# A change to a kernel

A Trainium2 kernel in Tile. Each change is traced through the code before it is run; then its result is given, and at the end why.

## The inputs

From the reference program:

~~~python
D_MODEL = 1024
BATCH = 1
SEQ = 1024
DEPTH = 1
GRID_W = 64
CTX_LEN = 256
EPS = 1e-6
SSD_HEADS = 16
SSD_HEAD_DIM = 64
SSD_INNER = SSD_HEADS * SSD_HEAD_DIM
SSD_GROUPS = 2
SSD_HPG = SSD_HEADS // SSD_GROUPS
SSD_STATE = 128
SSD_CONV = 3
SSD_CHUNK = 128
BC_WIDTH = SSD_GROUPS * SSD_STATE
XBC_WIDTH = SSD_INNER + 2 * BC_WIDTH
DA_HEADS = 4
DA_QK_DIM = 64
DA_V_DIM = 2 * DA_QK_DIM
DA_INNER = DA_HEADS * DA_V_DIM
Q_BLOCK = 128
ROPE_BASE = 10000.0
ROPE_AXIS_DIM = DA_QK_DIM // 2
MIX_WIDTH = SSD_INNER + DA_INNER
SPLITS = (SSD_INNER,
          SSD_INNER + XBC_WIDTH,
          SSD_INNER + XBC_WIDTH + 2 * SSD_HEADS,
          SSD_INNER + XBC_WIDTH + 2 * SSD_HEADS + DA_INNER,
          SSD_INNER + XBC_WIDTH + 2 * SSD_HEADS + 2 * DA_INNER)
IN_WIDTH = SPLITS[-1] + DA_INNER
D_FF = 2816
FFN_CONV = 3
kernel_name = 'hybrid_ssd_diffattn_dit_block'
F32 = jnp.float32
_first_inputs = setup_inputs
~~~

The reference program's inputs, by name, type and shape:

~~~text
x: float32 [1, 1024, 1024]
c: float32 [1, 1024]
ctx: float32 [1, 256, 1024]
c_ctx: float32 [1024]
w_mod: float32 [1, 1024, 6144]
b_mod: float32 [1, 6144]
norm1_g: float32 [1, 1024]
w_in: float32 [1, 1024, 4128]
conv_w: float32 [1, 3, 1536]
conv_b: float32 [1, 1536]
a_log: float32 [1, 2, 16]
dt_bias: float32 [1, 2, 16]
d_skip: float32 [1, 2, 16]
ssd_norm_g: float32 [1, 1024]
lam_q1: float32 [1, 64]
lam_k1: float32 [1, 64]
lam_q2: float32 [1, 64]
lam_k2: float32 [1, 64]
subln_g: float32 [1, 128]
w_out: float32 [1, 1536, 1024]
norm2_g: float32 [1, 1024]
w_up: float32 [1, 1024, 5632]
ffn_conv_w: float32 [1, 3, 2816]
ffn_conv_b: float32 [1, 2816]
w_down: float32 [1, 2816, 1024]
final_g: float32 [1024]
~~~

## The kernel

This version passes the check below. Parts that the changes do not touch are left out, as marked.

~~~python
import math
from contextlib import ExitStack
import numpy as np
import concourse.bass as bass
import concourse.tile as tile
from concourse import mybir
F32 = mybir.dt.float32
F32R = mybir.dt.float32r
AF = mybir.ActivationFunctionType
ALU = mybir.AluOpType
AX = mybir.AxisListType
PSUM = bass.MemoryType.PSUM
DRAM = bass.MemoryType.DRAM
P = 128
D = 1024
KT = D // P
SEQ = 1024
CTX = 256
TOK = SEQ + CTX
NT = TOK // P
CT = CTX // P
NL = SEQ // P
NH = 16
HD = 64
INNER = 1024
NG = 2
NS = 128
DA_H = 4
QK = 64
VD = 128
FF = 2816
NJ = FF // P
EPS = 1e-6
LAM_INIT = 0.8 - 0.6 * math.exp(-0.3 * 0)
GRID_W = 64
A_FILL = 0.9
FIRST_GAP = 12.0
S_BUFS = 6
Y_STEP0 = 4
B_FILL = 1.0
U_X, U_B, U_C, U_Z, U_Q, U_K = 0, 8, 10, 12, 20, 24
def r32(ap):
    return ap.bitcast(F32)
class Prog:
    def __init__(self, tc, io, dbg=None):
        self.tc, self.nc, self.io, self.dbg = tc, tc.nc, io, dbg or {}
        self.pin = False
    def pool(self, es, name, bufs=1, side="left", space=None):
        kw = dict(name=name, bufs=bufs, reuse_waits="tile")
        if space is not None:
            kw["space"] = space
        if space is None:
            kw["side"] = side
        if space is DRAM:
            kw.pop("reuse_waits")
        return es.enter_context(self.tc.tile_pool(**kw))
    def stat_pool(self, es, name, bufs):
        p = self.pool(es, name, bufs, space=PSUM)
        return lambda n: p.tile([P, 512], F32, tag="st", name=n)
    def split(self, hi, lo, src, lo_eng=None):
        nc = self.nc
        nc.scalar.copy(hi, src)
        (lo_eng or nc.vector).tensor_tensor(out=lo, in0=src, in1=hi, op=ALU.subtract)
    def load_w(self, src, kt=KT, w=P, gain=None):
        nc, wp = self.nc, self.wp
        raw = wp.tile([P, kt, w], F32, tag="raw", bufs=self.w_raw, name="w_raw")
        hi = wp.tile([P, kt, w], F32R, tag="hi", bufs=self.w_split, name="w_hi")
        lo = wp.tile([P, kt, w], F32R, tag="lo", bufs=self.w_split, name="w_lo")
        nc.sync.dma_start(raw, src)
        if gain is not None:
            nc.gpsimd.tensor_tensor(out=raw, in0=raw, in1=gain.unsqueeze(2).broadcast_to([P, kt, w]), op=ALU.mult)
        self.split(hi, lo, raw, nc.gpsimd)
        return hi, lo
    def pe(self, ins):
        if self.pin:
            self.tc.keep_in_program_order(ins)
        return ins
    def mm(self, out, lhsT, rhs, start=True, stop=True):
        self.pe(self.nc.tensor.matmul(out, lhsT=lhsT, rhs=rhs, start=start, stop=stop))
    def mm3(self, out, lhs, rhs, first, last):
        self.mm(out, lhs[0], rhs[0], first, False)
        self.mm(out, lhs[1], rhs[0], False, False)
        self.mm(out, lhs[0], rhs[1], False, last)
    def dense(self, out, w, xhi, xlo, t0, n):
        kt = w[0].shape[1]
        for k in range(kt):
            self.mm3(out, (w[0][:, k, :], w[1][:, k, :]),
                     (xhi[:, k, t0:t0 + n], xlo[:, k, t0:t0 + n]), k == 0, k == kt - 1)
    def col_sums(self, sp, pp, src):
        *_, part = self.col_sum_steps(sp, pp, src, len(src))
        return part
    def col_sum_steps(self, sp, pp, src, n):
        nc = self.nc
        for i, s in enumerate(src):
            m = s.shape[-1]
            sq = sp.tile([P, 512], F32, name="sq", bufs=self.sq_bufs)
            nc.scalar.activation(sq[:, :m], s, AF.Square)
            yield
            if i == 0:
# ... lines 100 to 103 left out
        part = sp.tile([P, 512], F32, name="part", bufs=1)
        nc.scalar.copy(part[:, :m], ps[:, :m])
        yield part[:, :m]
    def col_rstd(self, sp, pp, part, n_feat, s0=None):
        nc = self.nc
        nb = part.shape[-1] // P
        ps = pp("cr_ps")
# ... lines 111 to 114 left out
        rs = sp.tile([P, 4, w], F32, name="rcol", bufs=2)
# ... lines 116 to 126 left out
    def bcast_cols(self, sp, pp, rs, h):
        nc = self.nc
        dg = sp.tile([P, 4, P], F32, name="dg", bufs=self.dg_bufs)
        nb = rs.shape[1]
        for b in range(nb):
            nc.vector.tensor_scalar_mul(dg[:, b, :], self.ident, rs[:, b, h:h + 1])
        ps = pp("bc_ps")
        ps = ps[:, :nb * P]
        self.mm(ps, self.ones, dg[:, :nb, :].rearrange("p b t -> p (b t)"))
        return ps
    def rstd_steps(self, sp, pp, src, n, n_feat, out=None):
        for part in self.col_sum_steps(sp, pp, src, n):
            yield
        rs = self.col_rstd(sp, pp, part, n_feat)
        yield
        bc = self.bcast_cols(sp, pp, rs, 0)
        if out is None:
            out = sp.tile([P, 512], F32, name="rs", bufs=2)
        out = out[:, :bc.shape[-1]]
        self.nc.scalar.copy(out, bc)
        yield out
    def token_rstd(self, sp, pp, src, n_feat):
        *_, out = self.rstd_steps(sp, pp, src, len(src), n_feat)
        return out
    def build(self):
        with ExitStack() as es:
            self.consts(es)
            hw, att, ssd = ExitStack(), ExitStack(), ExitStack()
            self.startup(hw)
            self.wp = self.pool(hw, "wp", side="right")
            with ExitStack() as e:
                self.inproj(e)
            e_pm, e_pa = ExitStack(), ExitStack()
            self.pm = self.pool(e_pm, "pm", 3, space=PSUM)
            self.pa = self.pool(e_pa, "pa", 2, space=PSUM)
            self.pin = True
            at = self.attention(att)
            z = self.zproj(hw)
            self.run(at, z, A_FILL, False)
            hw.close()
            sd = self.ssd(ssd)
            self.run(at, sd, B_FILL, True)
            self.pin = False
            att.close()
            e_pa.close()
            def ssd_rest():
                for _ in sd:
                    pass
                ssd.close()
            with ExitStack() as e:
                self.mixffn(e, ssd_rest, e_pm)
    def run(self, at, filler, fill, drain):
        debt = 0.0
        for tile_no, gap in at:
            debt += fill * gap
            while debt > 0:
                cost = next(filler, None)
                if cost is None:
                    if not drain:
                        return
                    break
                debt -= cost
    def consts(self, es):
        nc, io = self.nc, self.io
        cp = self.cp = self.pool(es, "cp")
        self.dp = self.pool(es, "dp", space=DRAM)
        self.w_raw, self.w_split = 2, 3
        self.sq_bufs = self.dg_bufs = 2
        def ld(name, shape, src=None, eng=None):
            t = cp.tile(shape, F32, name="c_" + name)
            (eng or nc.gpsimd).dma_start(t, io[name] if src is None else src)
            return t
        self.cc = cp.tile([P, KT, 2], F32, name="cc")
        nc.scalar.dma_start(self.cc[:, :, 0], io["c_col"])
        nc.scalar.dma_start(self.cc[:, :, 1], io["cctx_col"])
        self.masks = ld("masks", [P, 3, P], eng=nc.scalar)
        self.ident, self.tri_f, self.tri_b = (self.masks[:, i, :] for i in range(3))
        self.ones = cp.tile([P, P], F32, name="ones")
        nc.vector.memset(self.ones, 1.0)
        self.gsel = cp.tile([P, 4], F32, name="gsel")
        nc.vector.tensor_reduce(out=self.gsel, in_=self.ident.rearrange("p (g r) -> p g r", r=32), axis=AX.X, op=ALU.add)
        nc.vector.tensor_scalar_mul(self.gsel, self.gsel, 1.0 / 32)
        self.eps = cp.tile([P, 1], F32, name="eps")
        nc.vector.memset(self.eps, EPS)
        self.inv32 = cp.tile([P, 2], F32, name="inv32")
# ... lines 212 to 219 left out
        self.subg = ld("subg", [P, 1])
        self.fcw = ld("fcw", [P, 3, NJ])
        self.fcb = ld("fcb", [P, NJ])
        bc = lambda n: io[n].broadcast_to([P, 32])
        alog = ld("alog", [P, 32], bc("alog"))
        self.dtb = ld("dtb", [P, 32], bc("dtb"))
        dsk = ld("dskp", [P, 2, KT])
        lamv = cp.tile([P, 4, QK], F32, name="lamv")
        for i, n in enumerate(("lq1", "lk1", "lq2", "lk2")):
            nc.gpsimd.dma_start(lamv[:, i, :], io[n].broadcast_to([P, QK]))
        for t in (self.convw, self.convb, self.gs):
            nc.vector.tensor_scalar_mul(t, t, 0.5)
        self.aneg = cp.tile([P, 32], F32, name="aneg")
        nc.scalar.activation(self.aneg, alog, AF.Exp)
        nc.vector.tensor_scalar_mul(self.aneg, self.aneg, -1.0)
        self.dsum = cp.tile([P, KT], F32, name="dsum")
        nc.vector.tensor_add(self.dsum, dsk[:, 0, :], dsk[:, 1, :])
        self.subg8 = cp.tile([P, 1], F32, name="subg8")
        nc.vector.tensor_scalar_mul(self.subg8, self.subg, 1.0 - LAM_INIT)
        lj = cp.tile([P, 2, QK], F32, name="lj")
        ls = cp.tile([P, 2], F32, name="ls")
# ... lines 241 to 244 left out
        self.nlam = cp.tile([P, 1], F32, name="nlam")
        nc.vector.tensor_sub(self.nlam, ls[:, 1:2], ls[:, 0:1])
        nc.vector.tensor_scalar_add(self.nlam, self.nlam, -LAM_INIT)
        self.sc = cp.tile([P, KT, 2], F32, name="sc")
        nc.scalar.activation(self.sc, self.cc, AF.Silu)
        self.s0 = cp.tile([P, NL, DA_H], F32, name="s0")
        self.modc = cp.tile([P, 2, 16], F32, name="modc")
        self.modl = cp.tile([P, 32], F32, name="modl")
        self.amod = cp.tile([P, 2, KT], F32, name="amod")
        self.vd = self.dp.tile([DA_H, 2, P, NT, VD], F32R, name="vd")
        self.qd = self.dp.tile([2, 4, 2, 2, 32, SEQ], F32R, name="qd")
        self.kd = self.dp.tile([2, 4, 2, 2, 32, TOK], F32R, name="kd")
        self.xtok = self.dp.tile([NT, P, INNER], F32, name="xtok")
        self.btok = self.dp.tile([NT, P, NG * NS], F32, name="btok")
        self.bt = self.dp.tile([NG, P, SEQ], F32, name="bt")
        self.ct = self.dp.tile([NG, P, SEQ], F32, name="ct")
        self.xs = self.dp.tile([KT, P, SEQ], F32, name="xs")
        self.zt = self.dp.tile([KT, P, SEQ], F32, name="zt")
        self.gd = self.dp.tile([NL, NG, P, 8, P], F32, name="gd")
        self.hbd = self.dp.tile([NT, P, INNER], F32, name="hbd")
        self.yd = self.dp.tile([KT, P, SEQ], F32, name="yd")
        self.od = self.dp.tile([DA_H, P, SEQ], F32, name="od")
        self.x1d = self.dp.tile([KT, P, SEQ], F32, name="x1d")
        self.gf_d = self.dp.tile([NJ, P, SEQ], F32, name="gf_d")
        self.atd = self.dp.tile([2, P, P], F32, name="atd")
        self.ead = self.dp.tile([2, P, P], F32, name="ead")
    def startup(self, es):
        nc, io = self.nc, self.io
        self.hlp = self.pool(es, "hl", side="right")
        hl = self.hl = [self.hlp.tile([P, KT, SEQ], F32R, name=f"hl{i}") for i in range(2)]
        self.hc_es = ExitStack()
        hcp = self.pool(self.hc_es, "hc")
        hc = self.hc = [hcp.tile([P, KT, CTX], F32R, name=f"hc{i}") for i in range(2)]
        self.vw_es = ExitStack()
        self.vwp, self.vws = self.pool(self.vw_es, "vwp"), []
        with ExitStack() as e:
            sp = self.pool(e, "st", 2, side="right")
            pp = self.pool(e, "stp", 1, space=PSUM)
            p2 = self.stat_pool(e, "stq", 2)
            xc = sp.tile([P, KT, CTX], F32, bufs=1, name="xc")
            nc.sync.dma_start(xc, io["ctxT"])
            xl = sp.tile([P, KT, SEQ], F32, bufs=1, name="xl")
            for t in range(2):
                for k in range(0, KT, 4):
                    sl = (slice(None), slice(k, k + 4), slice(t * 512, (t + 1) * 512))
                    nc.sync.dma_start(xl[sl], io["xT"][sl])
            parts = ((1, xc, hc, 0, CTX), (0, xl, hl, 0, 512), (0, xl, hl, 512, 512))
            def mod(g):
                pm = pp.tile([P, 256], F32, name="pm")
                nc.vector.memset(pm, 0.0)
                for k in range(KT):
                    wm = sp.tile([P, D], F32, bufs=4, name="wm")
                    nc.sync.dma_start(wm, io["wmA"][g, k])
                    for j in range(4):
                        nc.tensor.matmul(pm[32 * j:32 * j + 2, :], lhsT=self.sc[:, k, :],
                                         rhs=wm[:, j * 256:(j + 1) * 256], start=k == 0, stop=k == KT - 1,
                                         tile_position=(0, 32 * j))
                msb = sp.tile([P, 256], F32, bufs=1, name="msb")
                nc.vector.tensor_copy(msb, pm)
                pt = pp.tile([P, 2, P], F32, name="pt")
# ... lines 305 to 316 left out
            def normed(x, t0, n):
                rs = self.token_rstd(sp, p2, [x[:, k, t0:t0 + n] for k in range(KT)], D)
                for k in range(KT):
                    xs = x[:, k, t0:t0 + n]
                    (nc.gpsimd if k % 3 == 2 else nc.vector).tensor_tensor(out=xs, in0=xs, in1=rs, op=ALU.mult)
            def modulated(g):
                for v, x, (hi, lo), t0, n in parts:
                    for k in range(4 * g, 4 * g + 4):
                        xa = x[:, k, t0:t0 + n]
                        nc.vector.tensor_scalar(out=xa, in0=xa, scalar1=self.amod[:, v, k:k + 1],
                                                scalar2=self.modc[:, v, k:k + 1], op0=ALU.mult, op1=ALU.add)
                        self.split(hi[:, k, t0:t0 + n], lo[:, k, t0:t0 + n], xa, nc.gpsimd if k % 2 else nc.vector)
# ... lines 329 to 335 left out
    def load_v(self, half):
        nc = self.nc
        raw = self.vwp.tile([P, KT, 272], F32, name="vraw", bufs=1)
        w = [self.vwp.tile([P, KT, 272], F32R, name=f"vw{i}", bufs=2) for i in range(2)]
        nc.sync.dma_start(raw, self.io["wV"][half])
        self.split(w[0], w[1], raw, nc.gpsimd)
        self.vws.append(w)
        return w
    def mod_rest(self, mp, scb, c):
        nc = self.nc
        wt = mp.tile([P, D], F32, bufs=2, name="wt")
        nc.sync.dma_start(wt, self.io["wmB"][c])
        jk = mp.tile([P, D], F32, bufs=1, name="jk")
        nc.vector.scalar_tensor_tensor(out=jk, in0=wt, scalar=1.0, in1=scb, op0=ALU.mult, op1=ALU.mult,
                                       accum_out=self.modl[:, c:c + 1])
    def decay_prep(self, gp, c, g):
        nc = self.nc
        i, r0 = c + CT, c * NH + g * 8
        R = gp.tile([P, 2, 8, P], F32, name="R", bufs=2)
# ... lines 355 to 367 left out
    def inproj(self, es):
        nc, io, dp = self.nc, self.io, self.dp
        hl, hc = self.hl, self.hc
        es.callback(self.hc_es.close)
        with ExitStack() as e:
            mod_i = iter(range(32))
            def unit(u, ctx=True):
                w = self.load_w(io["wU"][u])
                pl = pp.tile([P, SEQ], F32, tag="lat", name="lat")
                pc = None
                if ctx:
                    pc = pp.tile([P, 512], F32, tag="sm", name="pc")
                    self.dense(pc[:, :CTX], w, *hc, 0, CTX)
                for t in range(2):
                    self.dense(pl[:, t * 512:(t + 1) * 512], w, *hl, t * 512, 512)
                return pc, pl
            dtt = self.dtt = self.cp.tile([P, 2, NT, NH], F32, name="dtt")
            with ExitStack() as e2:
# ... lines 386 to 388 left out
                scb = mp.tile([P, D], F32, name="scb")
                nc.gpsimd.dma_start(scb, io["c_row"].broadcast_to([P, D]))
                nc.scalar.activation(scb, scb, AF.Silu)
                for half in range(2):
                    whi, wlo = self.vws[half] if half < len(self.vws) else self.load_v(half)
                    vst = [vw.tile([P, NT, 256], F32R, name=f"vst{i}") for i in range(2)]
                    for i in range(NT):
                        h = hc if i < CT else hl
                        t0 = (i if i < CT else i - CT) * P
                        pv = vps.tile([P, 512], F32, name="pv")
                        for k in range(KT):
                            self.mm3(pv[:, :272], (h[0][:, k, t0:t0 + P], h[1][:, k, t0:t0 + P]),
                                     (whi[:, k, :], wlo[:, k, :]), k == 0, k == KT - 1)
                        nc.scalar.copy(vst[0][:, i, :], pv[:, :256])
                        nc.vector.tensor_tensor(out=vst[1][:, i, :], in0=pv[:, :256], in1=vst[0][:, i, :], op=ALU.subtract)
                        nc.vector.tensor_copy(dtt[:, half, i, :], pv[:, 256:272])
                        for m in (next(mod_i, None), next(mod_i, None)):
                            if m is not None:
                                self.mod_rest(mp, scb, m)
                    for hh in range(2):
# ... lines 409 to 412 left out
            prep = iter([(c, g) for c in range(NL) for g in range(NG)])
            gp = self.pool(e, "gpp")
            with ExitStack() as e2:
                rp = self.pool(e2, "rp", 2)
                cs = rp.tile([P, 2, SEQ], F32, bufs=1, name="cs")
                nc.sync.dma_start(cs, io["rope"])
                for pair in range(2):
                    for u0, ctx, dst in ((U_K, True, self.kd), (U_Q, False, self.qd)):
                        (ca, la), (cb, lb) = unit(u0 + 2 * pair, ctx), unit(u0 + 2 * pair + 1, ctx)
                        def put(ab, r, t0, n):
                            hi = rp.tile([P, 512], F32R, name="rhi", bufs=3)
                            lo = rp.tile([P, 512], F32R, name="rlo", bufs=3)
                            if ctx:
                                self.split(hi[:, :n], lo[:, :n], r)
                            else:
                                nc.scalar.mul(hi[:, :n], r, QK ** -0.5)
                                nc.vector.scalar_tensor_tensor(out=lo[:, :n], in0=r, scalar=QK ** -0.5, in1=hi[:, :n],
                                                               op0=ALU.mult, op1=ALU.subtract)
                            for s, t in ((0, hi), (1, lo)):
                                nc.sync.dma_start(r32(dst[pair, :, s, ab, :, t0:t0 + n]), r32(t[:, :n]))
# ... lines 433 to 436 left out
                        for t in range(2):
                            sl = slice(t * 512, (t + 1) * 512)
                            cos, sin = cs[:, 0, sl], cs[:, 1, sl]
                            tm = [rp.tile([P, 512], F32, name=f"tm{i}") for i in range(4)]
# ... lines 441 to 445 left out
                            put(1, tm[2], base + t * 512, 512)
                        if pair == 0 and ctx:
                            self.dt_prep(pp)
                        else:
                            for _ in range(4):
                                self.decay_prep(gp, *next(prep))
            for a in prep:
                self.decay_prep(gp, *a)
            with ExitStack() as e2:
                cvp = self.pool(e2, "cv", 2)
                def to_tok(u, y):
                    st = cvp.tile([P, NT, P], F32, name="st")
                    for i0 in range(0, NT, 4):
                        n = min(4, NT - i0)
                        pt = pp.tile([P, 4, P], F32, tag="tr", name="ptr")
                        for i in range(n):
                            nc.tensor.transpose(pt[:, i, :], y[:, (i0 + i) * P:(i0 + i + 1) * P], self.ident)
                        nc.any.tensor_copy(out=st[:, i0:i0 + n, :], in_=pt[:, :n, :])
                    if u < U_B:
                        dst = self.xtok[:, :, u * P:(u + 1) * P]
# ... lines 466 to 469 left out
                for u in range(12):
# ... lines 471 to 474 left out
                    y = cvp.tile([P, TOK], F32, bufs=4, name="y")
                    prev = (u, y) if ctx else None
                    for ps, o, n in ((pc, 0, CTX), (pl, CTX, SEQ)):
# ... lines 478 to 486 left out
                        th = cvp.tile([P, SEQ], F32, name="th")
# ... lines 488 to 492 left out
                    if u < U_B:
                        sk = cvp.tile([P, SEQ], F32, tag="th", name="sk")
# ... lines 495 to 497 left out
    def mod_finish(self):
        nc, cp = self.nc, self.cp
        nc.vector.tensor_add(self.modl, self.modl, self.bmod[:, 16:48])
        self.gate2, self.shift3, self.gate5 = self.modl[:, 0:8], self.modl[:, 8:16], self.modl[:, 24:32]
        self.a2 = cp.tile([P, KT], F32, name="a2")
        nc.vector.scalar_tensor_tensor(out=self.a2, in0=self.modl[:, 16:24], scalar=1.0, in1=self.g2,
                                       op0=ALU.add, op1=ALU.mult)
    def dt_prep(self, pp):
        nc, cp = self.nc, self.cp
        dt = self.dtt
        SH = [P, 2, NT, NH]
        bias = self.dtb.rearrange("p (d h) -> p d h", d=2).unsqueeze(2).broadcast_to(SH)
        an = self.aneg.rearrange("p (d h) -> p d h", d=2).unsqueeze(2).broadcast_to(SH)
        with ExitStack() as e:
            tp = self.pool(e, "dtp")
            t = [tp.tile(SH, F32, name=f"dt{i}") for i in range(4)]
# ... lines 514 to 528 left out
            self.acum = cp.tile(SH, F32, name="acum")
            da, acum, atot = t[0], self.acum, t[2]
            v.tensor_tensor(out=da, in0=dt, in1=an, op=ALU.mult)
            self.dte = cp.tile(SH, F32, name="dte")
            self.cd = cp.tile(SH, F32, name="cd")
            for d, tri in ((0, self.tri_f), (1, self.tri_b)):
                for lhs, o in ((tri, acum), (self.ones, atot)):
                    ps = pp.tile([P, 512], F32, tag="tr", name="psd")
                    nc.tensor.matmul(ps[:, :160], lhsT=lhs, rhs=da[:, d].rearrange("p t h -> p (t h)"), start=True, stop=True)
                    v.tensor_copy(o[:, d].rearrange("p t h -> p (t h)"), ps[:, :160])
                ps = pp.tile([P, 512], F32, tag="tr", name="psa")
                nc.tensor.matmul(ps[:, :P], lhsT=da[:, d, CT:, :].rearrange("p t h -> p (t h)"), rhs=tri, start=True, stop=True)
                row = tp.tile([P, 2, P], F32, name=f"row{d}")
                v.tensor_scalar_mul(row[:, 0, :], ps[:, :P], -1.0)
# ... lines 543 to 549 left out
    def zproj(self, es):
        nc = self.nc
        zp = self.pool(es, "zp", 2, side="right")
        for u in range(KT):
            w = self.load_w(self.io["wU"][U_Z + u])
            for t in range(2):
                p = self.pm.tile([P, 512], F32, tag="mm", name="pz")
# ... lines 557 to 562 left out
                zo = zp.tile([P, 512], F32, name="zo")
# ... lines 564 to 567 left out
    def attention(self, es):
        nc = self.nc
        ap = self.pool(es, "ap", 2)
        heads = {}
        def load_head(h):
            pair, hh = divmod(h, 2)
            S, K = [], []
            for c in range(2):
                hc = 2 * hh + c
                s = ap.tile([P, SEQ], F32R, name="S")
                nc.sync.dma_start(r32(s), r32(self.qd[pair, hc].rearrange("a b r t -> (a b r) t")))
                k2 = []
                for part in range(2):
                    kt = ap.tile([P, TOK], F32R, name=f"K{part}")
# ... lines 582 to 587 left out
            for s in range(2):
                vt = ap.tile([P, NT, VD], F32R, name=f"V{s}")
# ... lines 590 to 592 left out
        def scores(n, c, st):
            h, qt = divmod(n, NL)
            S, K, _ = heads[h]
            sc = self.pa.tile([P, TOK], F32, tag="sc", name="sc", bufs=1)
            for o, w in ((0, 512), (512, 512), (1024, 256)):
                for i in range(2):
                    self.mm(sc[:, o:o + w], S[c][:, qt * P:(qt + 1) * P], K[c][i][:, o:o + w], i == 0, i == 1)
            et = ap.tile([P, TOK], F32, name="et", bufs=3)
            acc = self.s0[:, qt, h:h + 1] if c == 0 else st[:, 4:5]
            nc.vector.tensor_reduce(out=st[:, c:c + 1], in_=sc, axis=AX.X, op=ALU.max, negate=True)
            nc.scalar.activation(et, sc, AF.Exp, bias=st[:, c:c + 1], accum_out=acc)
            return et
        def weigh(n, st, ex):
            h, qt = divmod(n, NL)
            nc.vector.reciprocal(out=st[:, 5:6], in_=st[:, 4:5])
            nc.vector.scalar_tensor_tensor(out=st[:, 6:7], in0=st[:, 5:6], scalar=self.nlam[:, 0:1],
                                           in1=self.s0[:, qt, h:h + 1], op0=ALU.mult, op1=ALU.mult)
            nc.vector.scalar_tensor_tensor(out=ex[0], in0=ex[1], scalar=st[:, 6:7], in1=ex[0], op0=ALU.mult, op1=ALU.add)
            return ex[0]
        def transpose(n, w, wt, gi):
            m = 4 if gi < 2 else 2
            tr = self.pa.tile([P, 4, P], F32, tag="tr", name="tr")
            for i in range(m):
                kt = gi * 4 + i
                self.pe(nc.tensor.transpose(tr[:, i, :], w[:, kt * P:(kt + 1) * P], self.ident))
            qi = n % 2
            hi, lo = (t[:, :m, qi * P:(qi + 1) * P] for t in wt[gi])
            self.split(hi, lo, tr[:, :m, :])
        def values(n, wt):
            h, qt = divmod(n, NL)
            v = heads[h][2]
            po = self.pa.tile([P, 512], F32, tag="tr", name="po")
            for kt in range(NT):
                g, i = divmod(kt, 4)
                self.mm3(po[:, :256], (v[0][:, kt, :], v[1][:, kt, :]), (wt[g][0][:, i, :], wt[g][1][:, i, :]),
                         kt == 0, kt == NT - 1)
            oo = ap.tile([P, 256], F32, name="oo")
            nc.scalar.copy(oo, po[:, :256])
            nc.sync.dma_start(self.od[h][:, (qt - 1) * P:(qt + 1) * P], oo)
        n_all = DA_H * NL
        wt, done, prev = None, None, None
        for n in range(n_all + 2):
            if n < n_all:
# ... lines 636 to 639 left out
                st = ap.tile([P, 8], F32, name="stat", bufs=4)
                e0 = scores(n, 0, st)
            if done is not None:
                values(*done)
                done = None
                long = False
            else:
                long = True
                yield n, 3.3 if n < n_all else 2.0
            if prev is not None:
                m, pst, pex = prev
                w = weigh(m, pst, pex)
            if n < n_all:
                e1 = scores(n, 1, st)
            if prev is not None:
                if m % 2 == 0:
                    wt = [[ap.tile([P, 4, 256], F32R, name=f"wt{s}", bufs=4) for s in range(2)] for _ in range(3)]
# ... lines 657 to 664 left out
    def ssd(self, es):
        nc = self.nc
        sp = self.pool(es, "sp", 2, side="right")
        def bc_h(t, d, i):
            return t[:, d, i, :].unsqueeze(2).broadcast_to([P, NH, HD])
        def load_tok(i):
            xt = sp.tile([P, INNER], F32, name="xt", bufs=3)
            nc.sync.dma_start(xt, self.xtok[i])
            bt = sp.tile([P, NG * NS], F32, name="btk", bufs=3)
            nc.sync.dma_start(bt, self.btok[i])
            return xt, bt
        def h3(t):
            return t.rearrange("p (h d) -> p h d", d=HD)
        def state_prep(d, i, xt):
            xw = sp.tile([P, INNER], F32, name="xw")
            nc.gpsimd.tensor_tensor(out=h3(xw), in0=h3(xt), in1=bc_h(self.dte, d, i), op=ALU.mult)
            return xw
        def state(d, i, prev, xw, bt):
            hn = sp.tile([P, INNER], F32, name="H0" if d == 0 else "hb")
            if prev is not None:
                nc.gpsimd.tensor_tensor(out=h3(hn), in0=h3(prev), in1=bc_h(self.cd, d, i), op=ALU.mult)
            for g in range(NG):
                sl = slice(g * 512, (g + 1) * 512)
                s = self.pm.tile([P, 512], F32, tag="mm", name="s")
# ... lines 689 to 694 left out
        def bwd(i):
            xt, bt = load_tok(i)
            xw = state_prep(1, i, xt)
            def go():
                self.Hb = state(1, i, self.Hb, xw, bt)
                if i != 1:
                    nc.sync.dma_start(self.hbd[{0: 9}.get(i, i - 1)], self.Hb)
                yield 3.4
            return go
        def fwd(i, tok):
            xt, bt = tok or load_tok(i)
            xw = state_prep(0, i, xt)
            def go():
                self.Hf = state(0, i, self.Hf, xw, bt)
                yield 3.4
            return go
        chunk = {}
        def main(c, g):
            i, cs, ks = c + CT, slice(c * P, (c + 1) * P), slice(4 * g, 4 * g + 4)
            if g == 0:
                tok = load_tok(i)
                hb = sp.tile([P, INNER], F32, name="hb")
                nc.sync.dma_start(hb, self.hbd[i])
                bl = sp.tile([P, NG, P], F32, name="bl")
                nc.sync.dma_start(bl, self.bt[:, :, cs].rearrange("g p t -> p g t"))
                cl = sp.tile([P, NG, P], F32, name="cl")
                nc.sync.dma_start(cl, self.ct[:, :, cs].rearrange("g p t -> p g t"))
                ea = sp.tile([P, 2, KT, P], F32, name="ea")
# ... lines 723 to 729 left out
            xsk = sp.tile([P, 4, P], F32, name="xsk")
            nc.sync.dma_start(xsk, self.xs[ks, :, cs].rearrange("k p t -> p k t"))
            zc = sp.tile([P, 4, P], F32, name="zc")
            nc.sync.dma_start(zc, self.zt[ks, :, cs].rearrange("k p t -> p k t"))
            G = sp.tile([P, 8, P], F32, name="G", bufs=3)
            nc.sync.dma_start(G, self.gd[c, g])
            def go():
                if g == 0:
                    ps = self.pm.tile([P, NG, P], F32, tag="mm", name="scs")
                    for gg in range(NG):
                        self.mm(ps[:, gg, :], bl[:, gg, :], cl[:, gg, :])
                    sc = sp.tile([P, NG, P], F32, name="sc")
                    nc.scalar.copy(sc, ps)
                    chunk[c, "s"] = sc
                    yield 0.44
# ... lines 745 to 747 left out
                for d, st in ((0, self.Hf), (1, hb)):
                    po = self.pm.tile([P, 4, P], F32, tag="mm", name="yo")
                    for q in range(4):
                        self.mm(po[:, q, :], st[:, (4 * g + q) * P:(4 * g + q + 1) * P], cl[:, g, :])
                    t = sp.tile([P, 4, P], F32, name=f"t{d}")
                    if d == 0:
                        nc.scalar.copy(t, po)
                        nc.gpsimd.tensor_tensor(out=t, in0=t, in1=ea[:, d, ks], op=ALU.mult)
                    else:
# ... lines 757 to 759 left out
                y = self.pm.tile([P, 4, P], F32, tag="mm", name="y")
# ... lines 761 to 764 left out
                yg = sp.tile([P, 4, P], F32, name="yg")
# ... lines 766 to 778 left out
        ready = []
        for n in range(len(units) + 1):
            if n < len(units):
                f, a = units[n]
                if f is fwd and a[1] is not None:
                    a = (a[0], chunk[a[1]][0])
                ready.append(f(*a))
            if n >= 1:
                yield from ready.pop(0)()
    def mixffn(self, es, ssd_rest, e_pm):
        nc, io = self.nc, self.io
        sls = [slice(t * 512, (t + 1) * 512) for t in range(2)]
        e_o, e_p2, e_x1, e_mx, e_ysl, e_ysr, e_ffn, e_fin = (ExitStack() for _ in range(8))
        yop = self.pool(e_o, "yop", 2)
        op = self.pool(e_o, "mo", 2)
        self.wp, self.w_split = self.pool(e_o, "wo"), 2
        p2 = self.stat_pool(e_p2, "mop", 3)
        os = [[op.tile([P, 512], F32, tag="yl", name="o", bufs=2 * DA_H) for h in range(DA_H)] for t in range(2)]
        for t in range(2):
# ... lines 798 to 800 left out
        x1 = self.pool(e_x1, "x1p", side="right").tile([P, KT, SEQ], F32, name="x1")
        yos = []
        for t in range(2):
            yo = [yop.tile([P, DA_H, 512], F32R, name=f"yo{i}") for i in range(2)]
            rc = self.col_rstd(op, p2, self.col_sums(op, p2, os[t]), VD, self.s0[:, 4 * t:4 * t + 4, :])
            for h, o in enumerate(os[t]):
                bc = self.bcast_cols(op, p2, rc, h)
                nc.vector.scalar_tensor_tensor(out=o, in0=o, scalar=self.subg8[:, 0:1], in1=bc,
                                               op0=ALU.mult, op1=ALU.mult)
                self.split(yo[0][:, h, :], yo[1][:, h, :], o)
            yos.append(yo)
        def y_parts(t, ys):
            for k in range(KT):
                y = sp.tile([P, 512], F32, name="yl", bufs=3)
                nc.sync.dma_start(y, self.yd[k][:, sls[t]])
                g = self.gs[:, k:k + 1]
                nc.scalar.mul(ys[0][:, k, :], y, g)
                nc.vector.scalar_tensor_tensor(out=ys[1][:, k, :], in0=y, scalar=g, in1=ys[0][:, k, :],
                                               op0=ALU.mult, op1=ALU.subtract)
                yield y
        def y_prep(t, pool, pp):
            ys = [pool.tile([P, KT, 512], F32R, name=f"ys{t}{i}") for i in range(2)]
            for rs in self.rstd_steps(sp, pp, y_parts(t, ys), KT, 4 * INNER):
                yield ys, rs
        def step(gen, n=1):
            r = None
            for _ in range(n):
                r = next(gen, r)
            return r
        self.pin = True
        sp = self.pool(e_mx, "mx", 2, side="right")
        self.sq_bufs, self.dg_bufs = 3, 1
        ysr = self.pool(e_ysr, "ysr", side="right")
        yp = y_prep(0, ysr, p2)
        for dt in range(KT):
            wa = self.load_w(io["wO"][dt][:, 8:12, :], kt=4)
            nc.sync.dma_start(x1[:, dt, :], io["xT"][:, dt, :])
            for t in range(2):
                p = self.pm.tile([P, 512], F32, tag="mm", name="pw")
# ... lines 840 to 847 left out
        e_pm.close()
        pu = self.pool(es, "pu", 8, space=PSUM)
        st = bank = lambda name: pu.tile([P, 512], F32, tag="b", name=name)
        tpool = [self.pool(es, "tp0", 4)]
        wp = self.pool(es, "wu")
        def operand(t):
            return [tpool[t].tile([P, 4, 512], F32R, tag="T", name=f"T{i}") for i in range(2)]
        def raw_w(src):
            raw = wp.tile([P, KT, P], F32, name="wraw", bufs=4)
            raw = raw[:, :src.shape[1], :]
            nc.sync.dma_start(raw, src)
            return raw
        def parts(src, lo_eng=None):
            kt = src.shape[1]
            hi, lo = (wp.tile([P, 4, P], F32R, name=n, bufs=3)[:, :kt, :] for n in ("whi", "wlo"))
            self.split(hi, lo, src, lo_eng or nc.gpsimd)
            return hi, lo
        def product(out, w, T, first, last):
            kt = w[0].shape[1]
            for k in range(kt):
                self.mm3(out, (w[0][:, k, :], w[1][:, k, :]), (T[0][:, k, :], T[1][:, k, :]),
                         first and k == 0, last and k == kt - 1)
        yp = y_prep(1, self.pool(e_ysl, "ysl"), st)
        def mix(t, ysr, each, half=lambda: None):
            ys, rs = ysr
            for dt in range(KT):
                raw = raw_w(io["wO"][dt][:, 0:8, :])
                p = bank("pb")
                for c in range(2):
                    ks = slice(4 * c, 4 * c + 4)
                    product(p, parts(raw[:, ks, :]), [y[:, ks, :] for y in ys], c == 0, c == 1)
                    half()
                tmp = sp.tile([P, 512], F32, name="tmp")
                nc.vector.scalar_tensor_tensor(out=tmp, in0=p, scalar=self.gate2[:, dt:dt + 1], in1=rs,
                                               op0=ALU.mult, op1=ALU.mult)
                nc.vector.tensor_tensor(out=x1[:, dt, sls[t]], in0=x1[:, dt, sls[t]], in1=tmp, op=ALU.add)
                nc.sync.dma_start(self.x1d[dt][:, sls[t]], x1[:, dt, sls[t]])
                each(dt)
        def norm2(t, k, rs):
            xk = x1[:, k, sls[t]]
            nc.vector.scalar_tensor_tensor(out=xk, in0=xk, scalar=self.a2[:, k:k + 1], in1=rs,
                                           op0=ALU.mult, op1=ALU.mult)
            nc.scalar.activation(xk, xk, AF.Identity, bias=self.shift3[:, k:k + 1], scale=1.0)
        def split_t(T, k, src, eng):
            self.split(T[0][:, k, :], T[1][:, k, :], src, eng)
        rs1 = wp.tile([P, 512], F32, tag="S", name="rs", bufs=S_BUFS)
        n2 = [self.rstd_steps(sp, st, [x1[:, k, sls[t]] for k in range(KT)], KT, D, rs1 if t else None)
              for t in range(2)]
        got = {}
        def each0(dt):
            step(n2[0])
        def half0():
            got["y"] = step(yp) or got.get("y")
        def each1(dt):
            step(n2[1])
            if dt > 2:
                return
            rs = step(n2[0])
            if dt == 2:
                for T, k0 in ((B11, 0), (B21, 4)):
                    for k in range(4):
                        norm2(0, k0 + k, rs)
                        split_t(T, k, x1[:, k0 + k, sls[0]], nc.gpsimd if k % 2 else nc.vector)
        mix(0, y0, each0, half0)
        B11, B21 = operand(0), operand(0)
        mix(1, got["y"], each1)
        class Unit:
            def __init__(u, i0):
                u.A = [raw_w(io["wUp"][i0 + i]) for i in range(2)]
                u.b = [None] * 4
            def sub(u, i, half):
                return u.A[i][:, 4 * half:4 * half + 4, :]
            def sums(u, in0, in1, op):
                t = wp.tile([P, 4, P], F32, name="S", bufs=S_BUFS)
                nc.gpsimd.tensor_tensor(out=t, in0=in0, in1=in1, op=op)
                return t
            def mul(u, src, T, eng=None):
                ps = bank("pu")
                product(ps, parts(src, eng), T, True, True)
                return ps
            def p1(u):
                ps = u.mul(u.sub(0, 0), B11)
                u.X = wp.tile([P, 512], F32, name="X", bufs=2)
                nc.scalar.copy(u.X, ps)
            def p2(u):
                u.P2 = u.mul(u.sub(0, 1), B21)
            def add(u, name, in0, in1):
                o = vp.tile([P, 512], F32, name=name)
                nc.vector.tensor_tensor(out=o, in0=in0, in1=in1, op=ALU.add)
                return o
            def p356(u, which):
                if which == 3:
                    u.S1 = u.sums(u.sub(1, 0), u.sub(1, 1), ALU.add)
                    u.S2 = u.sums(u.S1, u.sub(0, 0), ALU.subtract)
                    u.P3 = u.mul(u.sums(u.sub(0, 1), u.S2, ALU.subtract), B22)
                elif which == 5:
                    u.P5 = u.mul(u.S1, T1, nc.vector)
                else:
                    u.P6 = u.mul(u.S2, T2)
            def rest(u, put):
                U2 = u.add("U2", u.P6, u.X)
                put(0, 0, u.P2, u.X)
                U4 = u.add("U4", u.P5, U2)
                U3 = u.add("U3", u.mul(u.sums(u.sub(0, 0), u.sub(1, 0), ALU.subtract), T3), U2)
                put(0, 1, u.P3, U4)
                put(1, 1, u.P5, U3)
                put(1, 0, u.mul(u.sub(1, 1), T4, nc.vector), U3)
        def put_gate(gt):
            def put(i, t, ps, sb):
                nc.vector.tensor_tensor(out=gt[:, i, sls[t]], in0=ps, in1=sb, op=ALU.add)
            return put
        def put_val(us):
            def put(i, t, ps, sb):
                v = vp.tile([P, 512], F32, name="v")
                nc.vector.tensor_tensor(out=v, in0=ps, in1=sb, op=ALU.add)
                o = us[i][:, sls[t]]
                nc.gpsimd.tensor_tensor(out=o, in0=o, in1=v, op=ALU.mult)
            return put
        def conv(j, gate):
            u = gp.tile([P, SEQ], F32, name="u", bufs=3)
            nc.scalar.activation(u, gate, AF.Identity, bias=self.fcb[:, j:j + 1], scale=self.fcw[:, 1, j:j + 1])
            nc.vector.scalar_tensor_tensor(out=u[:, 1:], in0=gate[:, :SEQ - 1], scalar=self.fcw[:, 0, j:j + 1],
                                           in1=u[:, 1:], op0=ALU.mult, op1=ALU.add)
            nc.vector.scalar_tensor_tensor(out=u[:, :SEQ - 1], in0=gate[:, 1:], scalar=self.fcw[:, 2, j:j + 1],
                                           in1=u[:, :SEQ - 1], op0=ALU.mult, op1=ALU.add)
            nc.scalar.activation(u, u, AF.Silu)
            return u
        first = Unit(NJ), Unit(0)
        first[0].p1()
        step(n2[1])
        first[0].p2()
        step(n2[1])
        first[1].p1()
        rs = step(n2[1])
        first[1].p2()
        e_ysl.close()
        e_ysr.close()
        e_mx.close()
        tpool.append(self.pool(es, "tp1", 10))
        T1, T2, T3, B22, T4 = (operand(1) for _ in range(5))
        b11, b12, b21, b22 = ([x1[:, k0 + k, sls[t]] for k in range(4)] for k0, t in ((0, 0), (0, 1), (4, 0), (4, 1)))
        v, g = nc.vector, nc.gpsimd
        for k in range(4):
            norm2(1, 4 + k, rs)
            split_t(B22, k, b22[k], g)
        for u in first:
            u.p356(3)
        for k in range(4):
            norm2(1, k, rs)
            v.tensor_tensor(out=b11[k], in0=b12[k], in1=b11[k], op=ALU.subtract)
            split_t(T1, k, b11[k], v)
        for u in first:
            u.p356(5)
        for k in range(4):
            v.tensor_tensor(out=b12[k], in0=b22[k], in1=b12[k], op=ALU.subtract)
            v.tensor_tensor(out=b22[k], in0=b22[k], in1=b11[k], op=ALU.subtract)
            split_t(T2, k, b22[k], v)
        for u in first:
            u.p356(6)
        for k in range(4):
            split_t(T3, k, b12[k], g)
            g.tensor_tensor(out=b21[k], in0=b21[k], in1=b22[k], op=ALU.subtract)
            split_t(T4, k, b21[k], g)
        e_x1.close()
        gp = self.pool(e_ffn, "gp", side="right")
        vp = self.pool(e_ffn, "vp", 2, side="right")
        for j in range(0, NJ, 2):
            gate, val = first if j == 0 else (Unit(NJ + j), Unit(j))
            gt = gp.tile([P, 2, SEQ], F32, name="gt")
            us = None
            for u in (gate, val):
                put = put_gate(gt) if u is gate else put_val(us)
                if j:
                    u.p1()
                    u.p2()
                    for p in (3, 5, 6):
                        u.p356(p)
                u.rest(put)
                if u is gate:
                    us = [conv(j + i, gt[:, i, :]) for i in range(2)]
            for i in range(2):
                nc.sync.dma_start(self.gf_d[j + i], us[i])
        e_ffn.close()
        fp = self.pool(e_fin, "fin", 2, side="right")
        self.sq_bufs = 2
        nblk = (NJ + 3) // 4
        xs = [[], []]
        fn = [self.rstd_steps(fp, st, iter(xs[t]), KT, D) for t in range(2)]
        def finish(t, rs):
            for k, x in enumerate(xs[t]):
                nc.vector.scalar_tensor_tensor(out=x, in0=x, scalar=self.gf[:, k:k + 1], in1=rs,
                                               op0=ALU.mult, op1=ALU.mult)
                nc.sync.dma_start(io["outT"][k][:, sls[t]], x)
        for t in range(2):
            gs = []
            for b in range(nblk):
                T = operand(0 if b < 2 else 1)
                for k in range(4 * b, min(4 * b + 4, NJ)):
                    f = wp.tile([P, 512], F32, tag="S", name="gst", bufs=S_BUFS)
                    load = nc.sync.dma_start(f, self.gf_d[k][:, sls[t]])
                    self.split(T[0][:, k - 4 * b, :], T[1][:, k - 4 * b, :], f)
                gs.append(T)
            for dt in range(KT):
                x = fp.tile([P, 512], F32, name="xf", bufs=12)
                with self.tc.issue_after(load.ins):
                    nc.sync.dma_start(x, self.x1d[dt][:, sls[t]])
                p = bank("pd")
                for b in range(nblk):
                    if b % 2 == 0:
                        raw = raw_w(io["wD"][dt][:, 4 * b:min(4 * b + 8, NJ), :])
                    w = raw[:, 4 * (b % 2):min(4 * (b % 2) + 4, NJ - 4 * b + 4 * (b % 2)), :]
                    product(p, parts(w), gs[b], b == 0, b == nblk - 1)
                    if b == 0 and dt:
                        step(fn[t])
                    if t and dt == 0 and b < 3:
                        rs = step(fn[0])
                        if b == 2:
                            finish(0, rs)
                nc.vector.scalar_tensor_tensor(out=x, in0=p, scalar=self.gate5[:, dt:dt + 1], in1=x,
                                               op0=ALU.mult, op1=ALU.add)
                xs[t].append(x)
            if t == 0:
                step(fn[0])
        *_, rs = fn[1]
        finish(1, rs)
        e_fin.close()
def _col(a, n):
    return np.ascontiguousarray(np.asarray(a).reshape(n, P).T)
def _units(w, cols):
    k = w.shape[0] // P
    return w.reshape(k, P, w.shape[1])[:, :, cols].transpose(1, 0, 2)
def _rope_tables():
    inv = np.power(np.float32(10000.0), -np.arange(0, 32, 2, dtype=np.float32) / np.float32(32)).astype(np.float32)
    row = np.repeat(np.arange(SEQ // GRID_W), GRID_W).astype(np.float32)
    col = np.tile(np.arange(GRID_W), SEQ // GRID_W).astype(np.float32)
    ang = np.concatenate([(row[:, None] * inv).T, (col[:, None] * inv).T])
    ang = np.tile(ang, (4, 1))
    return np.ascontiguousarray(np.stack([np.cos(ang), np.sin(ang)], axis=1).astype(np.float32))
def layouts(i):
# ... lines 1087 to 1107 left out
    w_up = g("w_up")[0]
    a["wUp"] = np.stack([_units(w_up, d * P + np.arange(P)) for d in range(2 * NJ)])
    w_down = g("w_down")[0]
    a["wD"] = np.stack([_units(w_down, d * P + np.arange(P)) for d in range(KT)])
# ... lines 1112 to 1121 left out
    a["convb"] = _col(g("conv_b")[0], 12)
    a["fcw"] = g("ffn_conv_w")[0].reshape(3, NJ, P).transpose(2, 0, 1)
    a["fcb"] = _col(g("ffn_conv_b")[0], NJ)
    a["alog"] = g("a_log")[0].reshape(1, 32)
    a["dtb"] = g("dt_bias")[0].reshape(1, 32)
# ... lines 1127 to 1133 left out
def kernel(**inputs):
    import concourse.bacc as bacc
    from concourse.bass_utils import run_bass_kernel_spmd
    arrays = layouts(inputs)
    nc = bacc.Bacc("TRN2", target_bir_lowering=False, num_devices=1)
    io = {n: nc.dram_tensor(n, a.shape, mybir.dt.from_np(a.dtype), kind="ExternalInput").ap() for n, a in arrays.items()}
    io["outT"] = nc.dram_tensor("outT", (KT, P, SEQ), F32, kind="ExternalOutput").ap()
    with tile.TileContext(nc, schedule_with_timeline_sim=True) as tc:
        Prog(tc, io).build()
    r = run_bass_kernel_spmd(nc, [arrays], core_ids=[0])
    out = np.asarray(r.results[0]["outT"]).reshape(D, SEQ)
    return np.ascontiguousarray(out.T).reshape(1, SEQ, D)
~~~

## The check

Each version is built for the chip and then run in the instruction-level simulator with its race detector on. The run must end, and the outputs must be finite and agree with the reference within bounds. A version can fail by a data race, a semaphore race, a deadlock, NaN or inf, wrong values, a read of memory that it has not written, or a refusal by the build. The simulator fills memory that was never written with NaN and refuses most reads of bytes that still belong to an earlier tile. Tile gives a tile its slot at its first write; tiles of one tag take their slots in the order in which the code first writes them, while other ready work may be reordered; a deadlock over slots is found when the kernel is built.

## Change 1, to the kernel above

~~~diff
--- before.py
+++ after.py
@@ -34,8 +34,10 @@
 LAM_INIT = 0.8 - 0.6 * math.exp(-0.3 * 0)
 GRID_W = 64
 A_FILL = 0.9
+N_EARLY = 2
 FIRST_GAP = 12.0
-S_BUFS = 6
+S_BUFS = 4
+U_BUFS = 3
 Y_STEP0 = 4
 B_FILL = 1.0
 U_X, U_B, U_C, U_Z, U_Q, U_K = 0, 8, 10, 12, 20, 24
@@ -912,9 +914,11 @@
         B11, B21 = operand(0), operand(0)
         mix(1, got["y"], each1)
         class Unit:
-            def __init__(u, i0):
-                u.A = [raw_w(io["wUp"][i0 + i]) for i in range(2)]
-                u.b = [None] * 4
+            def __init__(u, i0, n=2):
+                u.i0, u.A, u.early = i0, [], False
+                u.load(n)
+            def load(u, n):
+                u.A += [raw_w(io["wUp"][u.i0 + len(u.A) + i]) for i in range(n)]
             def sub(u, i, half):
                 return u.A[i][:, 4 * half:4 * half + 4, :]
             def sums(u, in0, in1, op):
@@ -925,12 +929,15 @@
                 ps = bank("pu")
                 product(ps, parts(src, eng), T, True, True)
                 return ps
-            def p1(u):
+            def p1(u, keep=False):
                 ps = u.mul(u.sub(0, 0), B11)
-                u.X = wp.tile([P, 512], F32, name="X", bufs=2)
+                u.X = ep.tile([P, 512], F32, name="X1", bufs=N_EARLY) if keep else wp.tile([P, 512], F32, name="X", bufs=2)
                 nc.scalar.copy(u.X, ps)
-            def p2(u):
+            def p2(u, keep=False):
                 u.P2 = u.mul(u.sub(0, 1), B21)
+                if keep:
+                    ps, u.P2, u.early = u.P2, ep.tile([P, 512], F32, name="P2", bufs=N_EARLY), True
+                    nc.scalar.copy(u.P2, ps)
             def add(u, name, in0, in1):
                 o = vp.tile([P, 512], F32, name=name)
                 nc.vector.tensor_tensor(out=o, in0=in0, in1=in1, op=ALU.add)
@@ -964,7 +971,7 @@
                 nc.gpsimd.tensor_tensor(out=o, in0=o, in1=v, op=ALU.mult)
             return put
         def conv(j, gate):
-            u = gp.tile([P, SEQ], F32, name="u", bufs=3)
+            u = gp.tile([P, SEQ], F32, name="u", bufs=U_BUFS)
             nc.scalar.activation(u, gate, AF.Identity, bias=self.fcb[:, j:j + 1], scale=self.fcw[:, 1, j:j + 1])
             nc.vector.scalar_tensor_tensor(out=u[:, 1:], in0=gate[:, :SEQ - 1], scalar=self.fcw[:, 0, j:j + 1],
                                            in1=u[:, 1:], op0=ALU.mult, op1=ALU.add)
@@ -972,7 +979,8 @@
                                            in1=u[:, :SEQ - 1], op0=ALU.mult, op1=ALU.add)
             nc.scalar.activation(u, u, AF.Silu)
             return u
-        first = Unit(NJ), Unit(0)
+        early = [Unit(i0, 1) for i0 in (NJ + 2, 2)[:N_EARLY]]
+        first = Unit(NJ, 1), Unit(0, 1)
         first[0].p1()
         step(n2[1])
         first[0].p2()
@@ -981,6 +989,13 @@
         rs = step(n2[1])
         first[1].p2()
         e_ysl.close()
+        ep = self.pool(es, "ep")
+        for u in early:
+            u.p1(True)
+            u.p2(True)
+            u.A = []
+        for u in first:
+            u.load(1)
         e_ysr.close()
         e_mx.close()
         tpool.append(self.pool(es, "tp1", 10))
@@ -1012,14 +1027,17 @@
         gp = self.pool(e_ffn, "gp", side="right")
         vp = self.pool(e_ffn, "vp", 2, side="right")
         for j in range(0, NJ, 2):
-            gate, val = first if j == 0 else (Unit(NJ + j), Unit(j))
+            gate, val = first if j == 0 else early if j == 2 and N_EARLY == 2 else (Unit(NJ + j), Unit(j))
+            for u in (gate, val):
+                u.load(2 - len(u.A))
             gt = gp.tile([P, 2, SEQ], F32, name="gt")
             us = None
             for u in (gate, val):
                 put = put_gate(gt) if u is gate else put_val(us)
                 if j:
-                    u.p1()
-                    u.p2()
+                    if not u.early:
+                        u.p1()
+                        u.p2()
                     for p in (3, 5, 6):
                         u.p356(p)
                 u.rest(put)
~~~

### Trace

1. Hunks in order.
 - Constants: `N_EARLY = 2` and `U_BUFS = 3` are new; `S_BUFS` goes from 6 to 4. It sizes tag "S" of pool `wp` ("wu"), [P,512] F32, 2 KiB per slot.
 - `Unit.__init__`/`load`: a unit may load one or two `wraw` tiles (tag of 4 slots, 4 KiB each); `u.b` goes.
 - `p1`/`p2`: with `keep`, X goes to tag "X1" and P2 is copied from its PSUM bank to tag "P2", both in pool `ep`, 2 slots each.
 - `conv`: `bufs=U_BUFS`, which is still 3.
 - `early` units (24 and 2) and `first` units (22 and 0) are built with one raw tile each.
 - `ep` opens after `e_ysl.close()`; early p1/p2 run, `u.A = []`, then `first` loads its second tiles.
 - FFN loop: j == 2 uses `early`, tops up raws, and skips p1/p2 for early units.

2. Do the raw indices stay right? `load` forms `u.i0 + len(u.A) + i`, and the comprehension is complete before `+=` extends the list. `first[0]` gets 22, then 23; `first[1]` gets 0, then 1. Early units empty A, so at j = 2 `u.load(2 - len(u.A))` gives load(2): 24, 25 and 2, 3. At j = 0 it is load(0), and at j = 4 and j = 20 a fresh unit has two and loads none. The indices match the old ones.

3. Can `wraw` run out? Four tiles are written: early0, early1, first0, first1. The two `first` top-ups need slots 5 and 6, that is, the slots of the early tiles. Those are last read by `parts` inside early `p1(True)` and `p2(True)`, which precede the top-ups in code. `first` then holds four through `rest`. At j = 2 four more replace them after j = 0 has finished with them. This closes.

4. Are X1 and P2 written before they are read? `u.p1(True)` sets `u.X` by `nc.scalar.copy(u.X, ps)`. In `p2`, the right side of the tuple assignment is evaluated first, so `ps` is the bank and `u.P2` the new tile, then copied by ScalarE, which may read PSUM. At j = 2 `put(0, 0, u.P2, u.X)` reads both from SBUF on VectorE, and P2 can be in SBUF legally. B11 and B21 were filled in `each1` at dt == 2 and remain in tp0, with its 4 slots not reused until the down projection. This closes.

5. PSUM: tag "b" has 8 banks. For early units the product banks are freed by the ScalarE copies. The two P2 banks of `first` stay held until `rest`, as before the change. Six other banks remain while four early products pass through; each is freed by its copy. No added wait comes back on itself.

6. Space, and stack order. `ep` opens on the left after ysl left, and tp1 opens on top of it. In the FFN phase, per partition: tp0 4 × 8192 = 32768; tp1 10 × 8192 = 81920; wu 16384 (wraw) + 12288 (whi, wlo) + 8192 (S) + 4096 (X) = 40960; ep 8192; gp 8192 (gt) + 12288 (u) = 20480; vp four names × 2 × 2048 = 16384. That makes 200704. The printed `cp` tiles add about 10192 (dtt, acum, dte and cd 5120; masks 1536; lamv 1024; ones and lj 512 each; the rest small), giving about 210896. The Trainium skill puts usable SBUF at about 208 KiB, or 212992. Some `cp` tiles are in omitted lines, so the total is not exact; about 2 KiB is left for them and for padding. The printed lines show no overflow.

7. Does a 4-slot "S" tag carry the stage it serves? Users at this point: `rs1 = wp.tile(... tag="S" ...)`, written by the third `step(n2[1])`, and every `sums` result. Then `for u in first: u.p356(3)` runs, unit a then unit b.
 - Unit a writes S1a, S2a and a temporary Ta (`u.sub(0, 1)` minus S2a). With rs1, four slots are full.
 - Ta is last read by `parts` in P3a, so its slot returns and S1b takes it.
 - S2b needs another. Live: rs1, S1a, S2a, S1b. rs1 is last read by `norm2(1, k, rs)` for k = 0..3, which comes after this loop in code but runs on VectorE and ScalarE with no need of an S tile. It can be scheduled ahead, so S2b may obtain that slot.
 - Tb then needs a slot. Live: S1a, S2a, S1b, S2b, which is all four.

8. Which instruction frees one of those? S1a is last read by `u.P5 = u.mul(u.S1, T1, nc.vector)`, S2a by `u.P6 = u.mul(u.S2, T2)`, and likewise for b. All four readers are in the loops after `p356(3)`. Each reader is `split` in `parts`, which writes new `whi` and `wlo` tiles.

9. Could the reader of S1a be moved ahead of Tb? Its `whi` tile follows the `whi` tile of P3b in code, and tiles of one tag are first written in code order. P3b's `whi` is written by `nc.scalar.copy(hi, src)` with src = Tb. So Tb waits for a slot of S1a; S1a's last reader waits for its `whi` turn behind P3b's `whi`; and P3b's `whi` waits for Tb. The cycle is closed, and three `whi` slots do not help, because the order binds, not the count. S2a, S1b and S2b sit further back in the same tag order.

10. Is the count consistent with the passing constant 6? There rs1 + S1a + S2a + S1b + S2b + one temporary = 6, which fits exactly. If rs1 is released early the need is still 5, one above 4. The later loop (j ≥ 2) takes one unit at a time: S1, S2 and a temporary make 3, so 4 slots suffice there. Only the interleaved `first` pair exceeds it, and the diff leaves that pair's three separate loops in place.

11. Remaining place, the down projection: `gst` tiles in tag "S" are loaded and split one by one, so four slots only reduce overlap.

12. Weighing. Indices, raw slots, PSUM banks and the new `ep` tiles all close; space is narrow but not shown to overflow. The slot cycle on tag "S" holds on every schedule that keeps tag order, and is found while building. The forecast is a deadlock at the temporary of `first[1].p356(3)`.

Verdict before the run: it deadlocks (chance of passing: 4 in 100).

### Result

The version deadlocked.

~~~text
DeadlockException: Deadlock detected!
Tile wraw_9213 (needed by I-9214, InstDMACopy from kernel.py::860) is waiting for a slot of tag 'wraw' (without tag= or offset=, a tile's tag is its name) of pool 'wu' (bufs=4); all of that tag's slots are held by wraw_8713, wraw_8715, wraw_8888, wraw_8890.
Tile S_8950 (needed by I-8951, InstTensorTensor from kernel.py::926) is waiting for a slot of tag 'S' (without tag= or offset=, a tile's tag is its name) of pool 'wu' (bufs=4); all of that tag's slots are held by S_8923, S_8925, S_8946, S_8948.
Tile gt_9221 (needed by I-9281, InstTensorTensor from kernel.py::964) is waiting for a slot of tag 'gt' (without tag= or offset=, a tile's tag is its name) of pool 'gp' (bufs=1); all of that tag's slots are held by gt_9100.
If the tiles on a line above must be live at the same time, raise bufs= for their tag or give some of them another tag.
  line 1159, in kernel: with tile.TileContext(nc, schedule_with_timeline_sim=True) as tc:
~~~

## Trying a fix

Steps 7 to 9 found it: S_8950 is the temporary of `first[1].p356(3)`, and S_8923, S_8925, S_8946, S_8948 are both units' S1 and S2. A fifth slot cures it. `U_BUFS = 2` pays for it, since by step 6 little space is left.

~~~diff
--- before.py
+++ after.py
@@ -37,6 +37,6 @@
 N_EARLY = 2
 FIRST_GAP = 12.0
-S_BUFS = 4
-U_BUFS = 3
+S_BUFS = 5
+U_BUFS = 2
 Y_STEP0 = 4
 B_FILL = 1.0
~~~

The message shows `rs1` already released, so five slots hold four sums and one temporary. FFN space is about 200704 + 2048 - 4096 = 198656 bytes, or 208848 with the printed `cp` tiles, below 212992. Two `u` slots hold one pair `us`; the next pair waits for stores that depend on no later `u`. Left-out `cp` tiles and a fault hidden behind the deadlock are the remaining risks, both modest. Chance of passing: 84 in 100.

The patched version was refused by the build.

~~~text
ValueError: Not enough space for pool "fin" with 36.0625 kb per partition, max_allocated=0 in MemoryType.SB. There was 35.15625 kb per partition left
  Pool allocated at kernel.py:58
  line 1160, in kernel: Prog(tc, io).build()
  line 154, in build: with ExitStack() as es:
~~~

### A second try, on top of the first

The build stops on space before it can confirm that the first fault is gone. The first patch fell short: its space sum covered the FFN phase, where `gp` and `vp` now need 32 KiB, but not the `fin` pool that follows. At 2 KiB per full tile, `fin` holds `xf` 24, `sq` 4, `rs` 4, `part` 2, `dg` 2 and two small `rcol` slots: the 36.0625 of the message against 35.15625 left. The fifth `S` slot took the 2 KiB that tips it, on top of the 8 KiB of `ep`; `u` is closed by then, so `U_BUFS = 2` gives nothing back here. A repair must free 0.90625 KiB while `fin` is open. Dropping one `xf` slot frees 2 KiB and keeps the early units; in code order the code has nine `xf` tiles live at once, not twelve.

~~~diff
--- before.py
+++ after.py
@@ -1067,5 +1067,5 @@
                 gs.append(T)
             for dt in range(KT):
-                x = fp.tile([P, 512], F32, name="xf", bufs=12)
+                x = fp.tile([P, 512], F32, name="xf", bufs=11)
                 with self.tc.issue_after(load.ins):
                     nc.sync.dma_start(x, self.x1d[dt][:, sls[t]])
~~~

`fin` shrinks to 34.0625 against 35.15625. The eight `xf` tiles of t = 0 live until `finish(0, rs)`, called during dt = 0 of t = 1, so at most nine are live at once in code order and eleven suffice. `x1` needs 32 and `gp` with `vp` needs 32 in the same gap, so both fit. The remaining risk is the slot schedule of tag "S", which this build did not reach; five slots should carry it because the first message showed `rs1` released. Chance of passing: 87 in 100.

The patched version passed the check.

The run confirms five S slots, two `u` slots and eleven `xf` slots together; the patched version was not run on a chip. The patch cures the fault for the check and keeps both early units. It gives up one slot each of `u` and `xf`, and whatever overlap they allowed. Calling `first[1].p356(3)` after `first[0].p356(5)` should let four S slots suffice; no run tried that.

## Why change 1 failed

The deciding rule is the one on tags: their tiles are first written in code order. A reader that would free an S slot therefore cannot write its `whi` ahead of the `whi` that waits for an S tile. The need is 2 × 2 + 1 = 5. Before the change six slots protected these lines, enough for the five and `rs1`. The message's lines on 'wraw' and 'gt' concern later work queued behind this one.

The second run showed a limit of space. Pools that are open together share a partition, so a slot added to `wu`, which stays open on the left, is paid in every later phase. A saving in `gp` ends when `e_ffn` closes, before `fin` opens.

On a chip. The build stops while the instructions are being ordered, so no program exists and nothing reaches a chip.

The trace in hindsight. Steps 7 to 10 decided it, and they hold. No slot was held by `rs1`, which settles the doubt in step 7: it was released, and the shortage remained. Step 3's count of `wraw` also agrees, its four holders being the raws of the two `first` units.

Step 6 left the `cp` total open. The second run's 35.15625 KiB is 36000 bytes; with about 208 KiB usable and 165888 for tp0, wu, ep and tp1, `cp` takes about 11000. Change 1 itself would then need about 211700 in the FFN phase, which fits. With five S slots and three `u` slots it would be about 213700, so the cut in `u` was needed as well.

The patched version keeps `N_EARLY = 2` and passes, so the early results were right when used at j == 2, as steps 2 and 4 had traced.

To carry over. When a change lowers the slots of a tag, count the tiles live at once in the most interleaved user, here two units' S1 and S2 plus a temporary. Then check whether their last readers must write another tag's tiles behind the one that is waiting. When a slot is added back, sum the space again for every later phase in which its pool is open.
